# A change to a kernel

A Trainium2 kernel in raw Bass. Each change is traced through the code before it is run; then its result is given, and at the end why.

## The inputs

From the reference program:

~~~python
D_MODEL = 2048
BATCH = 1
SEQ = 256
DEPTH = 1
DEC_BATCH = 8
DEC_SEQ = 8
PAST_LEN = 256
PAGE_SIZE = 128
HEAD_DIM = 128
NSA_HEADS = 8
NSA_KV_HEADS = 2
NSA_GROUP = NSA_HEADS // NSA_KV_HEADS
CMP_LEN = 32
CMP_STRIDE = 16
SEL_BLOCK = 64
SEL_TOP_N = 16
WINDOW = 512
FORCE_BONUS = 1.0e4
MOBA_HEADS = 4
MOBA_BLOCK = 256
MOBA_TOP_K = 3
MEM_HEADS = 4
N_MEM = 256
NSA_Q_BLOCK = 64
MOBA_Q_BLOCK = 32
NSA_WIDTH = NSA_HEADS * HEAD_DIM
NSA_KV_WIDTH = NSA_KV_HEADS * HEAD_DIM
MOBA_WIDTH = MOBA_HEADS * HEAD_DIM
MEM_WIDTH = MEM_HEADS * HEAD_DIM
N_BRANCH = 3
IN_SPLITS = (NSA_WIDTH, 2 * NSA_KV_WIDTH, 2 * NSA_KV_WIDTH, 2 * NSA_KV_WIDTH, 3 * NSA_HEADS, NSA_WIDTH,
             MOBA_WIDTH, 2 * MOBA_WIDTH, MOBA_WIDTH, MEM_WIDTH, MEM_WIDTH, N_BRANCH * D_MODEL)
IN_WIDTH = sum(IN_SPLITS)
RMS_EPS = 1e-6
NEG_INF = -1e30
kernel_name = 'hybrid_nsa_moba_memory_step'
_drawn_inputs = setup_inputs
def setup_inputs(seed: int = 0) -> dict:
    key = jax.random.key(seed)
    ks = jax.random.split(key, 24)
    f32 = jnp.float32
    n_pages = PAST_LEN // PAGE_SIZE
    n_pool = (5 * DEC_BATCH * n_pages + 3) // 4
    win_rows = min(WINDOW, PAST_LEN)
    def nrm(k, shape, scale):
        return jax.random.normal(k, shape, f32) * scale
    page_table = jax.random.permutation(ks[0], n_pool)[:DEC_BATCH * n_pages].reshape(DEC_BATCH, n_pages).astype(jnp.int32)
    return {
        'x_prompt': nrm(ks[1], (BATCH, SEQ, D_MODEL), 1.0),
        'x_sample': nrm(ks[2], (DEC_BATCH, DEC_SEQ, D_MODEL), 1.0),
        'cache_cmp_kv': nrm(ks[3], (DEPTH, n_pool, PAGE_SIZE, 2, NSA_KV_HEADS, HEAD_DIM), 1.0),
        'cache_sel_kv': nrm(ks[4], (DEPTH, n_pool, PAGE_SIZE, 2, NSA_KV_HEADS, HEAD_DIM), 1.0),
        'cache_moba_kv': nrm(ks[5], (DEPTH, n_pool, PAGE_SIZE, 2, MOBA_HEADS, HEAD_DIM), 1.0),
        'cache_win_kv': nrm(ks[6], (DEPTH, DEC_BATCH, win_rows, 2, NSA_KV_HEADS, HEAD_DIM), 1.0),
        'cache_mem_kv': nrm(ks[7], (DEPTH, DEC_BATCH, N_MEM, 2, MEM_HEADS, HEAD_DIM), 1.0),
        'page_table': page_table,
        'mem_prompt': nrm(ks[8], (BATCH, N_MEM, D_MODEL), 1.0),
        'norm_g': 1.0 + nrm(ks[9], (DEPTH, D_MODEL), 0.1),
        'w_in': nrm(ks[10], (DEPTH, D_MODEL, IN_WIDTH), D_MODEL ** -0.5),
        'phi_pos': nrm(ks[11], (DEPTH, 2, CMP_LEN, HEAD_DIM), 0.1),
        'phi_w1': nrm(ks[12], (DEPTH, 2, CMP_LEN, HEAD_DIM, HEAD_DIM), (CMP_LEN * HEAD_DIM) ** -0.5),
        'phi_w2': nrm(ks[13], (DEPTH, 2, HEAD_DIM, HEAD_DIM), HEAD_DIM ** -0.5),
        'mem_norm_g': 1.0 + nrm(ks[14], (DEPTH, D_MODEL), 0.1),
        'w_mem_kv': nrm(ks[15], (DEPTH, D_MODEL, 2 * MEM_WIDTH), D_MODEL ** -0.5),
        'w_br_nsa': nrm(ks[16], (DEPTH, NSA_WIDTH, D_MODEL), NSA_WIDTH ** -0.5),
        'w_br_moba': nrm(ks[17], (DEPTH, MOBA_WIDTH, D_MODEL), MOBA_WIDTH ** -0.5),
        'w_br_mem': nrm(ks[18], (DEPTH, MEM_WIDTH, D_MODEL), MEM_WIDTH ** -0.5),
        'w_out': nrm(ks[19], (DEPTH, D_MODEL, D_MODEL), D_MODEL ** -0.5),
        'final_norm_g': 1.0 + nrm(ks[20], (D_MODEL,), 0.1),
    }
def setup_inputs(seed=0):
    import zlib
    import numpy as np
    out = dict(_drawn_inputs(seed))
    spreads = {}
    factors = {'phi_pos': 5.805}
    for name, (base, spread) in spreads.items():
        noise = np.random.default_rng([zlib.crc32(name.encode()), seed]).standard_normal(out[name].shape)
        drawn = base * np.exp(spread * noise) if base else spread * noise
        out[name] = jnp.asarray(drawn.astype(out[name].dtype))
    for name, factor in factors.items():
        out[name] = (out[name] * factor).astype(out[name].dtype)
    return out
~~~

## The kernel

This version passes the check below. Parts that the changes do not touch are left out, as marked.

~~~python
import numpy as np
import concourse.bass as bass
from concourse import mybir
from contextlib import ExitStack
P = 128
D_MODEL, SEQ, DEC_BATCH, DEC_SEQ, PAST, PAGE = 2048, 256, 8, 8, 256, 128
HD, NSA_H, GROUPS, MOBA_H, MEM_H, N_MEM = 128, 8, 2, 4, 4, 256
REP = NSA_H // GROUPS
CMP_LEN, CMP_STRIDE = 32, 16
N_CMP = SEQ // CMP_STRIDE - 1
EPS = 1e-6
NEG = -1e30
KB = D_MODEL // P
# ... lines 14 to 17 left out
KEYS_S = PAST + DEC_SEQ
SEQS = DEC_BATCH + 1
SCALE = HD ** -0.5
W_CMP, W_SEL, W_WIN, W_GN = 1024, 1536, 2048, 2560
W_ZN, W_QB, W_KB, W_ZB, W_QM, W_ZM, W_GM = 2584, 3608, 4120, 5144, 5656, 6168, 6680
NG = 3 * NSA_H
J_K, J_MEM, J_CMP, J_Q, J_PHI, J_V, J_Z, J_G0, J_MRG, J_OUT, J_END = 0, 4, 8, 10, 16, 20, 24, 32, 40, 64, 72
# ... lines 25 to 31 stand in the diff
i32 = mybir.dt.int32
ALU = mybir.AluOpType
ACT = mybir.ActivationFunctionType
AX = mybir.AxisListType.X
class Chain:
    def __init__(self, eng, sem):
        self.eng, self.sem, self.n, self.reg, self.per, self.at = eng, sem, 0, None, 0, 0
# ... lines 39 to 44 left out
    def add(self, ins):
# ... lines 46 to 50 left out
    def link(self, ins):
        self.wait(self.add(ins))
    def settle(self):
        self.n, self.at = self.n + self.at, 0
def build(nc, A):
    ctx = ExitStack()
    with ctx:
# ... lines 58 to 67 left out
        def fixed(name, shape, dt=f32):
            t = at(name, shape, dt, top[0])
            top[0] += -(-4 * int(np.prod(shape[1:])) // 32) * 32
            return t
# ... lines 72 to 76 left out
        ident = fixed("ident", [P, P])
        ones = fixed("ones", [P, P])
# ... lines 79 to 89 left out
        st = fixed("st", [P, 16])
# ... lines 91 to 173 left out
        bt = fixed("bt", [P, 3, TOK])
        top[0] = Z_
        y_t = fixed("y_t", [P, KB, TOK])
        y_out = fixed("y_out", [P, 2, KB, HALF])
        y_sq = fixed("y_sq", [P, 2, TOK])
        y_ss = fixed("y_ss", [P, TOK])
# ... lines 180 to 185 stand in the diff
        vnew_dram = nc.dram_tensor("vnew_scratch", [N_SMP, 8 * P], f32, kind="Internal").ap()
        def two(name):
            return [sem(f"{name}{u}") for u in range(2)]
        raw_ready, hi_ready, lo_ready, mm_done, w_free = [two(n) for n in ("raw_ready", "hi_ready", "lo_ready", "mm_done", "w_free")]
        v_out, g12_rdy = two("v_out"), two("g12_rdy")
        m_in, raw1_in = [[sem(f"{name}{n}") for n in range(4)] for name in ("m_in", "raw1_in")]
# ... lines 192 to 194 left out
        (gains_in, ones_rdy, wg0_rdy, hi1_rdy, lo1_rdy, x_squared, m_squared, x_summed, m_summed, ss_done, rms_v, rms_r, hi_x, lo_x, hi_m, lo_m, gn_in, gn_rdy, gn_done, gn_copied,
         consts_in, g_turned, g_tanh, g_rows, pages_in, cmp_in, cmp_in2, c_hi_rdy, c_lo_rdy, c_half, mem_back, pos_in, own_cmp, hid_x, hid_e, hid_rdy, kc_done,
         kc_rdy, im_v, im_r, im_rdy, v_turned, v_rows_rdy, kv_out, gate_wr, gate_rd, vnew_wr, win_wr) = [sem(n) for n in (
             "gains_in ones_rdy wg0_rdy hi1_rdy lo1_rdy x_squared m_squared x_summed m_summed ss_done rms_v rms_r hi_x lo_x hi_m lo_m gn_in gn_rdy gn_done gn_copied "
             "consts_in g_turned g_tanh g_rows pages_in cmp_in cmp_in2 c_hi_rdy c_lo_rdy c_half mem_back pos_in own_cmp hid_x hid_e hid_rdy kc_done "
             "kc_rdy im_v im_r im_rdy v_turned v_rows_rdy kv_out gate_wr gate_rd vnew_wr win_wr").split()]
        (s_ready, vc_rdy, max_rdy, exp_done, p_ready, pt_ready, pt_copied, o_ready, o_copied, z_rdy, z_tanh, z_done, g0_rdy,
         smp_saved, pt_win_copied) = [sem(n) for n in ("s_ready vc_rdy max_rdy exp_done p_ready pt_ready pt_copied o_ready "
                                        "o_copied z_rdy z_tanh z_done g0_rdy smp_saved pt_win_copied").split()]
        (b_staged, kt_in, vs_in, bs_ready, bvc_rdy, bmax_rdy, bexp_done, bp_ready, bpt_ready, bpt_copied, brow_ready,
# ... lines 205 to 213 stand in the diff
        def one(t, idx, n=TOK, first=0):
            return t[:, bass.ds(idx, 1), first:first + n].rearrange("p a c -> p (a c)")
        def positions(half):
            return slice(0, CMP_STRIDE) if half is None else slice(half * CMP_STRIDE // 2, (half + 1) * CMP_STRIDE // 2)
        def raw_blocks(c, q0, q1, half):
            return cmp_t[:, c, q0:q1, :].rearrange("p q (g s n) -> p (q g) s n", g=PAGES, s=CMP_STRIDE)[:, :, positions(half), :]
# ... lines 220 to 233 left out
        def _(sp):
            def weight_tile(u, j):
                sp.wait_ge(lo_ready[u], j + 1)
                sp.dma_start(raw[:, u, :, :].rearrange("p k c -> p (k c)"),
                             A["stream"][bass.ds(j * 2 + u, 1), :, :].rearrange("a p c -> p (a c)")
                             ).then_inc(raw_ready[u], 16)
            def weight_tiles(j0, j1):
                with sp.Fori(j0, j1) as j:
                    for u in range(2):
                        weight_tile(u, j)
            def memory_rows(n):
                sp.dma_start(m_t[:, 4 * n:4 * n + 4, :], A["m_t"][:, 4 * n:4 * n + 4, :]).then_inc(m_in[n], 16)
            def page_of(b, n):
                return sp.value_load(pages[0:1, b * PAGES + n:b * PAGES + n + 1], min_val=0, max_val=A["n_pool"] - 1)
            def compression_page(b, n):
                page = page_of(b, n)
                for c in range(2):
                    sp.dma_start(cmp_t[:, c, 2 * b:2 * b + 2, n * PAGE:(n + 1) * PAGE],
                                 A["cmp_pages"][bass.ds(page, 1), c, :, :, :].rearrange("a p g r -> p (a g) r")).then_inc(cmp_in if b < FIRST_SEQS else cmp_in2, 16)
            for u in range(2):
                sp.sem_inc(raw_ready[u], 16)
            for n, (k0, k1) in enumerate(HEAD):
                sp.dma_start(raw[:, 0, k0:k1, :].rearrange("p k c -> p (k c)"), A["stream"][0, :, k0 * P:k1 * P]).then_inc(raw0_in[n], 16)
                if n:
                    sp.dma_start(x_t[:, (k0 + k1) // 2:k1, :], A["x_t"][:, (k0 + k1) // 2:k1, :]).then_inc(x_in[n], 16)
            for n in range(4):
                sp.dma_start(raw[:, 1, 4 * n:4 * n + 4, :].rearrange("p k c -> p (k c)"),
                             A["stream"][1, :, 4 * n * P:(4 * n + 4) * P]).then_inc(raw1_in[n], 16)
            sp.wait_ge(mm_done[0], 2)
# ... lines 263 to 268 left out
            for u in range(2):
                sp.wait_ge(mm_done[u], J_MEM + 5)
            sp.wait_ge(pages_in, 16)
# ... lines 272 to 277 left out
            sp.wait_ge(lo_ready[1], J_V + 1)
            for n in range(4):
                sp.dma_start(raw[:, 1, 4 * n:4 * n + 4, :].rearrange("p k c -> p (k c)"),
                             A["stream"][2 * J_V + 1, :, 4 * n * P:(4 * n + 4) * P]).then_inc(v_raw_in[n], 16)
            sp.sem_inc(raw_ready[1], 16)
            weight_tiles(J_V + 1, J_Z + 1)
            weight_tile(0, J_Z + 1)
            def load_keys(b):
                for n in range(PAGES):
                    page = page_of(b, n)
                    sp.dma_start(kt_nsa[:, 0:2, n * PAGE:(n + 1) * PAGE],
                                 A["sel_k"][bass.ds(page, 1)].rearrange("a p g r -> p (a g) r")).then_inc(kt_in, 16)
                    sp.dma_start(kt_moba[:, :, n * PAGE:(n + 1) * PAGE],
                                 A["moba_k"][bass.ds(page, 1)].rearrange("a p g r -> p (a g) r")).then_inc(kt_in, 16)
                sp.dma_start(kt_nsa[:, 2:4, 0:PAST], A["win_k"][b]).then_inc(kt_in, 16)
                sp.dma_start(kt_mem[:], A["mem_k"][b]).then_inc(kt_in, 16)
            def load_values(b):
                for n in range(PAGES):
                    page = page_of(b, n)
                    sp.dma_start(vs_sel[:, n, :], A["sel_v"][bass.ds(page, 1)].rearrange("a p c -> p (a c)")).then_inc(vs_in, 16)
                    sp.dma_start(vs_moba[:, n, :], A["moba_v"][bass.ds(page, 1)].rearrange("a p c -> p (a c)")).then_inc(vs_in, 16)
                sp.dma_start(vs_win[:], A["win_v"][b].rearrange("n p c -> p n c")).then_inc(vs_in, 16)
                sp.dma_start(vs_mem[:], A["mem_v"][b].rearrange("n p c -> p n c")).then_inc(vs_in, 16)
                sp.dma_start(vs_new[0:DEC_SEQ, :], vnew_dram[b * DEC_SEQ:(b + 1) * DEC_SEQ, :]).then_inc(vs_in, 16)
            for i in range(NSA_H):
                weight_tile(1, J_Z + i + 1)
                if i == NSA_H - 1:
                    sp.wait_ge(o_ready, NSA_H)
                    sp.wait_ge(vnew_wr, 16)
                    sp.wait_ge(new_zero, 1)
                    load_values(0)
                weight_tile(0, J_Z + i + 2)
                if i == NSA_H - 2:
                    sp.wait_ge(s_ready, 3 * NSA_H)
                    sp.wait_ge(kv_out, 32)
                    sp.wait_ge(smp_saved, 2)
                    load_keys(0)
                if i == NSA_H - 1:
                    sp.wait_ge(bs_ready, 3)
                    load_keys(1)
            for b in range(DEC_BATCH):
                weight_tile(1, J_G0 + b + 1)
                if b + 1 < DEC_BATCH:
                    sp.wait_ge(brow_ready, b + 1)
                    load_values(b + 1)
                weight_tile(0, J_G0 + b + 2)
                if b + 2 < DEC_BATCH:
                    sp.wait_ge(bs_ready, 3 * (b + 2))
# ... lines 326 to 335 stand in the diff
                pool.sem_inc(v_out[u], 16)
            pool.wait_ge(x_in[3], 32)
            pool.dma_start(w_gn[:], A["w_gn"]).then_inc(gn_in, 16)
            pool.dma_start(fold[:], A["fold"]).then_inc(gn_in, 16)
            pool.wait_ge(mm_done[1], 4)
            pool.dma_start(pages[:], A["page_table"]).then_inc(pages_in, 16)
            for dst, name in ((w_phi2, "phi_w2"), (dist, "dist"), (mask_cmp, "mask_cmp"),
                              (vis_cmp, "vis_cmp"), (slopes, "slopes"), (ident, "ident")):
                pool.dma_start(dst[:], A[name]).then_inc(consts_in, 16)
# ... lines 345 to 359 left out
            pool.dma_start(cmp_t[:, :, 2 * SEQS, :], A["phi_pos"]).then_inc(pos_in, 16)
            for u in range(2):
                pool.wait_ge(w_free[u], J_CMP + 2 + 1)
            pool.dma_start(A["mem_out"][0:4].rearrange("t p c -> p t c"), kv_t[:, 12:16, 0:N_MEM]).then_inc(kv_out, 16)
            pool.dma_start(A["kv_out"][0:12].rearrange("t p c -> p t c"), kv_t[:, 0:12, :]).then_inc(kv_out, 16)
# ... lines 365 to 376 left out
            for dst, name in ((bias_nsa, "bias_nsa"), (bias_moba, "bias_moba")):
                pool.dma_start(dst[:], A[name]).then_inc(bias_in, 16)
# ... lines 379 to 391 left out
            for n in range(DEC_BATCH):
                pool.wait_ge(mm_done[1], J_MRG + 2 * n + 2)
                pool.dma_start(A["win_old"][n], A["cache_win"][n]).then_inc(win_wr, 16)
            for u in range(2):
                pool.wait_ge(mm_done[u], J_OUT + 1)
            pool.dma_start(y_t[:], A["x_t"]).then_inc(y_in, 16)
            pool.wait_ge(mrg_rdy, KB)
            nc.gpsimd.memset(y_ss[:], 0.0).then_inc(y_sums, 1)
            with pool.Fori(0, KB // 2 - 1) as k:
                for u in range(2):
                    pool.wait_ge(w_free[u], k + (J_OUT + 2))
# ... lines 403 to 408 stand in the diff
                pool.wait_ge(v_out[u], 16 * 7)
        @block.scalar
        def _(act):
            def split_hi(u, j):
                act.wait_ge(raw_ready[u], j * 16 + 16)
                act.wait_ge(mm_done[u], j + 1)
                nc.scalar.activation(w_hi[:, u], raw[:, u], ACT.Copy).then_inc(hi_ready[u], 1)
            act.sem_inc(v_rows_rdy, 2)
            act.dma_start(gains[:], A["gains"]).then_inc(gains_in, 16)
            for n, (k0, k1) in enumerate(HEAD):
                last = (k0 + k1) // 2 if n else k1
                act.dma_start(x_t[:, k0:last, :], A["x_t"][:, k0:last, :]).then_inc(x_in[n], 16)
            act.sem_inc(x_in[0], 16)
            def high_part(hi, x, gain, k0, k1, done):
                for kb in range(k0, k1):
                    nc.scalar.activation(hi[:, kb, :], x[:, kb, :], ACT.Identity, scale=gains[:, gain, kb:kb + 1]).then_inc(done, 1)
# ... lines 425 to 427 left out
            nc.scalar.activation(st[:, 15:16], ones[:, 0:1], ACT.Identity)
            act.wait_ge(gains_in, 16)
            def first_high(n):
                act.wait_ge(raw1_in[n], 16)
                nc.scalar.activation(w_hi[:, 1, 4 * n:4 * n + 4], raw[:, 1, 4 * n:4 * n + 4], ACT.Copy).then_inc(hi1_rdy, 1)
            for n, (k0, k1) in enumerate(HEAD):
                act.wait_ge(x_in[n], 32)
                high_part(h_hi, x_t, 0, k0, k1, hi_x)
# ... lines 436 to 456 left out
            nc.scalar.activation(inv[:], rt[:, 0, :], ACT.Sqrt).then_inc(rms_r, 1)
# ... lines 458 to 463 left out
            nc.scalar.activation(inv_m[:], rt[:, 0, 0:N_MEM], ACT.Sqrt).then_inc(rms_r, 1)
            act.wait_ge(im_v, 1)
            nc.scalar.activation(st[:, 10:12], st[:, 8:10], ACT.Sqrt).then_inc(im_r, 1)
            act.wait_ge(g_turned, 1)
            nc.scalar.activation(gate_rows[:], P0[:, 0:384].rearrange("p (n c) -> p n c", c=P)[:, :, 0:NG],
                                 ACT.Tanh, scale=0.5).then_inc(g_tanh, 1)
            def turned_v(u, n, idx, m, new):
# ... lines 471 to 474 left out
                nc.scalar.activation(v_rows[:, :, bass.ds(idx * P, P)],
                                     tb[:, 0:256].rearrange("p (n d) -> p n d", n=2), ACT.Copy).then_inc(v_rows_rdy, 1)
                act.dma_start(A["kv_out"][bass.ds(m + 12, 1)].rearrange("a p c -> p (a c)"), v_tmp[:, u, :]).then_inc(v_out[u], 16)
# ... lines 478 to 486 left out
            for n in range(2):
                nc.scalar.activation(mem_rows[:, n, :], (S2, OB)[n][:], ACT.Copy, scale=st[:, 10 + n:11 + n]).then_inc(v_rows_rdy, 2)
            act.wait_ge(v_rows_rdy, 2 + 4)
            for n in range(2):
                act.dma_start(A["memv_out"][n * P:(n + 1) * P], mem_rows[:, n, :]).then_inc(v_out[n], 16)
# ... lines 492 to 495 left out
            def cmp_high(c, q0, q1, half=None):
                src, dst = raw_blocks(c, q0, q1, half), high_blocks(q0, q1, half)
                nc.scalar.activation(dst, src, ACT.Copy).then_inc(c_hi_rdy, 1)
# ... lines 499 to 508 left out
            def hidden_tanh(c):
                act.wait_ge(hid_x, c + 1)
                nc.scalar.activation(he[:, c, 0:270], hx[:, c, 0:270], ACT.Tanh, scale=0.5).then_inc(hid_e, 1)
# ... lines 512 to 524 left out
            for n in range(4):
                act.wait_ge(v_raw_in[n], 16)
                nc.scalar.activation(w_hi[:, 1, 4 * n:4 * n + 4], raw[:, 1, 4 * n:4 * n + 4], ACT.Copy).then_inc(v_hi_rdy, 1)
# ... lines 528 to 533 left out
            def softmax_rows(p, n, bias):
                nc.scalar.activation(p, p, ACT.Exp, bias=bias, accum_out=sums[:, n:n + 1]).then_inc(exp_done, 1)
# ... lines 536 to 550 left out
            def sample_exps(b):
                act.wait_ge(bmax_rdy, b * 3 + 1)
                nc.scalar.activation(pb_nsa[:, 0:KEYS_S], pb_nsa[:, 0:KEYS_S], ACT.Exp, bias=nmx[:, 0:1], accum_out=sums[:, 0:1]).then_inc(bexp_done, 1)
# ... lines 554 to 556 left out
                nc.scalar.activation(pb_moba[:, 0:KEYS_S], pb_moba[:, 0:KEYS_S], ACT.Exp, bias=nmx[:, 2:3], accum_out=sums[:, 2:3]).then_inc(bexp_done, 1)
                act.wait_ge(bmax_rdy, b * 3 + 3)
                nc.scalar.activation(pb_mem[:], S2[:, 0:N_MEM], ACT.Exp, bias=nmx[:, 3:4], accum_out=sums[:, 3:4]).then_inc(bexp_done, 1)
            def z_tanh_tile(u, i):
# ... lines 561 to 564 left out
                nc.scalar.activation(z_tmp[:], z_t[:, i * 2 + u, :], ACT.Tanh, scale=0.5).then_inc(z_tanh, 1)
# ... lines 566 to 569 left out
            for i in range(NSA_H):
                act.wait_ge(pt_ready, i * 3 + 2)
                nc.scalar.activation(pt_ab[:, 1, :], P1[:], ACT.Copy).then_inc(pt_win_copied, 1)
                z_tanh_tile(0, i)
                act.wait_ge(o_ready, i + 1)
                nc.scalar.activation(o_t[:, i, 0:SEQ], OB[:, 0:SEQ], ACT.Copy)
                nc.scalar.activation(o_t[:, i + NSA_H, 0:SEQ], OB[:, SEQ:2 * SEQ], ACT.Copy).then_inc(o_copied, 1)
# ... lines 577 to 581 left out
            def gate0_tile(u, b):
                split_hi(u, b + (J_G0 + 1))
                act.wait_ge(w_free[u], b + (J_G0 + 2))
                nc.scalar.activation(g0_t[:, b * 2 + u, :], g0_t[:, b * 2 + u, :], ACT.Tanh, scale=0.5).then_inc(g0_rdy, 1)
            for b in range(DEC_BATCH):
# ... lines 587 to 590 left out
                nc.scalar.activation(o_win[:], OB[:, 64:P], ACT.Copy).then_inc(bo_copied, 1)
                nc.scalar.activation(o_t[:, NSA_H:HEADS, SEQ + b * DEC_SEQ:SEQ + (b + 1) * DEC_SEQ],
                                     OB[:, P:3 * P].rearrange("p (h t) -> p h t", t=32)[:, :, 0:DEC_SEQ], ACT.Copy).then_inc(bo_copied, 1)
                gate0_tile(1, b)
            def oz_high(h0, h1):
                for h in range(h0, h1):
                    act.wait_ge(oz_rdy, h + 1)
                    nc.scalar.activation(oz_hi[:, h, :], oz[:, h % 2, :], ACT.Copy).then_inc(oz_hi_rdy, 1)
            oz_high(0, 4)
            for k in range(KB // 2):
                for br in range(2):
                    for u in range(2):
                        split_hi(u, k * 3 + (J_MRG + br + 1))
                        act.wait_ge(w_free[u], k * 3 + (J_MRG + br + 2))
                        nc.scalar.activation(g12[:, u, br, :], g12[:, u, br, :], ACT.Tanh, scale=0.5).then_inc(g12_rdy[u], 1)
                        if k == 0 and br * 2 + u < 3:
                            oz_high(4 + 4 * (br * 2 + u), 8 + 4 * (br * 2 + u))
                for u in range(2):
                    split_hi(u, k * 3 + (J_MRG + 3))
                    act.wait_ge(mrg_rdy, k * 2 + u + 1)
                    nc.scalar.activation(mrg_hi[:, k * 2 + u, :], bt[:, 0, :], ACT.Copy).then_inc(mrg_hi_rdy, 1)
            def gained_block(kb):
                act.wait_ge(w_free[kb % 2], kb // 2 + (J_OUT + 2))
                nc.scalar.activation(y_out[:, :, kb, :], y_t[:, kb, :].rearrange("p (h c) -> p h c", h=2), ACT.Copy,
                                     scale=gains[:, 2, kb:kb + 1]).then_inc(y_gained, 1)
            def gained_half(u, h):
                kb = KB - 2 + u
                act.wait_ge(y_put, 2 * h + u + 1)
                nc.scalar.activation(y_out[:, h, kb, :], y_t[:, kb, h * HALF:(h + 1) * HALF], ACT.Copy, scale=gains[:, 2, kb:kb + 1]).then_inc(y_gained, 1)
            def squared_half(h):
                act.wait_ge(y_put, 2 * h + 1)
                nc.scalar.activation(y_last[:, 2 * h, :], y_t[:, KB - 2, h * HALF:(h + 1) * HALF], ACT.Square).then_inc(y_squared, 1)
            nc.scalar.activation(st[:, 14:15], ones[:, 0:1], ACT.Sqrt)
            for k in range(KB // 2 - 1):
                for u in range(2):
                    split_hi(u, k + (J_OUT + 1))
                    if k:
# ... lines 628 to 639 stand in the diff
            def split_lo(u, j):
                dve.wait_ge(hi_ready[u], j + 1)
                nc.vector.tensor_tensor(w_lo[:, u], raw[:, u], w_hi[:, u].bitcast(f32), ALU.subtract).then_inc(lo_ready[u], 1)
            for u in range(2):
                dve.sem_inc(lo_ready[u], 1)
                dve.sem_inc(w_free[u], 1)
            dve.sem_inc(hi_ready[0], 1)
            dve.sem_inc(lo_ready[0], 1)
            dve.sem_inc(mrg_lo_rdy, 1)
            nc.vector.memset(ones[:], 1.0).then_inc(ones_rdy, 1)
            def root_input(n, total, v_sem):
                nc.vector.tensor_scalar(rt[:, 0, 0:n], total, 1.0 / D_MODEL, EPS, ALU.mult, ALU.add).then_inc(v_sem, 1)
            def inverse_root(n, out, r_sem, count):
                v, t, y = rt[:, 0, 0:n], rt[:, 1, 0:n], out[:, 0:n]
                dve.wait_ge(r_sem, count)
                ch.link(nc.vector.reciprocal(y, y))
                ch.link(nc.vector.tensor_tensor(t, y, y, ALU.mult))
                ch.link(nc.vector.tensor_tensor(t, t, v, ALU.mult))
                ch.link(nc.vector.tensor_scalar(t, t, -0.5, 1.5, ALU.mult, ALU.add))
                ch.link(nc.vector.tensor_tensor(y, y, t, ALU.mult))
            def low_part(lo, x, hi, gain, k0, k1, ready, done):
                for kb in range(k0, k1):
                    dve.wait_ge(ready, kb + 1)
# ... lines 663 to 667 left out
            def gained(w, kbs, width):
                g = gains[:, 0, kbs].unsqueeze(2).to_broadcast([P, kbs.stop - kbs.start, width])
# ... lines 670 to 674 left out
            def add_quarter(sq, n, squared, summed):
                dve.wait_ge(squared, n + 1)
                nc.vector.tensor_tensor(sq[:, 0:4], sq[:, 0:4], sq[:, 4 * n:4 * n + 4], ALU.add).then_inc(summed, 1)
                dve.wait_ge(summed, n)
            def add_last(sq, total, summed):
                nc.vector.tensor_tensor(sq[:, 0:2], sq[:, 0:2], sq[:, 2:4], ALU.add).then_inc(summed, 1)
                dve.wait_ge(summed, 4)
                nc.vector.tensor_tensor(total, sq[:, 0, :], sq[:, 1, :], ALU.add).then_inc(summed, 1)
# ... lines 683 to 723 left out
            nc.vector.tensor_tensor(v_tmp[:, 0, :], P0[:, 0:TOK], inv[:], ALU.mult).then_inc(gn_copied, 1)
# ... lines 725 to 736 left out
            nc.vector.tensor_scalar(st[:, 8:10], P1[:, N_MEM:N_MEM + 2], 1.0 / D_MODEL, EPS, ALU.mult, ALU.add).then_inc(im_v, 1)
# ... lines 738 to 744 left out
            nc.vector.scalar_tensor_tensor(y, t, 1.5, y, ALU.add, ALU.mult).then_inc(im_rdy, 1)
            ch.settle()
            dve.wait_ge(g_tanh, 1)
            nc.vector.tensor_scalar(gate_rows[:], gate_rows[:], 0.5, 0.5, ALU.mult, ALU.add).then_inc(g_rows, 1)
# ... lines 749 to 752 left out
            for k in range(2):
                for u in range(2):
                    dve.wait_ge(mm_done[u], J_MEM + 2 + k)
                    nc.vector.tensor_tensor(kv_t[:, 12 + 2 * k + u, 0:N_MEM], ((S0, S1), W)[k][u][:, 0:N_MEM], inv_m[:], ALU.mult).then_inc(w_free[u], 1)
                    split_lo(u, J_MEM + 1 + k)
            def value_tile(u, j, m, n, scale):
                dve.wait_ge(mm_done[u], j + 2)
                dve.wait_ge(v_out[u], m * 16 + 16)
                nc.vector.tensor_tensor(v_tmp[:, u, 0:n], W[u][:, 0:n], scale[:, 0:n], ALU.mult).then_inc(w_free[u], 1)
# ... lines 762 to 776 left out
            def query_tile(u, j, slot):
                dve.wait_ge(mm_done[u], j + 2)
                nc.vector.scalar_tensor_tensor(slot, W[u][:, 0:TOK], SCALE, inv[:], ALU.mult, ALU.mult).then_inc(w_free[u], 1)
# ... lines 780 to 793 left out
            def hidden_in(c):
# ... lines 795 to 799 left out
                nc.vector.scalar_tensor_tensor(rows, second[:, 0:288].rearrange("p (q n) -> p q n", n=CMP_STRIDE)[:, :, 1:CMP_STRIDE],
                                               st[:, c:c + 1], rows, ALU.add, ALU.add).then_inc(hid_x, 1)
# ... lines 802 to 835 left out
            def prompt_softmax(i):
# ... lines 837 to 849 left out
                if i % REP == 0:
                    nc.vector.tensor_copy(vc_g[0:N_CMP, :], S1[0:N_CMP, 384:512]).then_inc(vc_rdy, 1)
# ... lines 852 to 877 left out
            def sample_softmax(b):
# ... lines 879 to 882 left out
                nc.vector.tensor_scalar_mul(nmx[:, 0:1], st[:, 2:3], -1.0).then_inc(bmax_rdy, 1)
# ... lines 884 to 886 left out
                nc.vector.tensor_scalar_mul(nmx[:, 2:3], st[:, 3:4], -1.0).then_inc(bmax_rdy, 1)
# ... lines 888 to 922 left out
            def z_gated(u, i):
                slot = z_t[:, i * 2 + u, :]
                dve.wait_ge(z_tanh, i * 2 + (u + 1))
                nc.vector.scalar_tensor_tensor(slot, z_tmp[:], 1.0, slot, ALU.add, ALU.mult).then_inc(z_done, 1)
            for i in range(NSA_H):
                dve.wait_ge(pt_ready, i * 3 + 1)
                nc.vector.tensor_copy(pt_ab[:, 0, :], P0[:]).then_inc(pt_copied, 1)
# ... lines 930 to 945 left out
            def gate0_scaled(u, b):
                dve.wait_ge(mm_done[u], b + (J_G0 + 2))
                nc.vector.tensor_tensor(g0_t[:, b * 2 + u, :], W[u][:, 0:TOK], inv[:], ALU.mult).then_inc(w_free[u], 1)
            dve.wait_ge(z_done, HEADS)
            for b in range(DEC_BATCH):
                dve.wait_ge(bpt_ready, b * 3 + 1)
                nc.vector.tensor_copy(ptb[0][:].rearrange("p n c -> p (n c)"), P0[:, 0:384]).then_inc(bpt_copied, 1)
                dve.wait_ge(bpt_ready, b * 3 + 2)
                nc.vector.tensor_copy(ptb[1][:].rearrange("p n c -> p (n c)"), P1[:, 0:384]).then_inc(bpt_copied, 1)
# ... lines 955 to 964 left out
                nc.vector.tensor_tensor(o_t[:, 0:NSA_H, SEQ + b * DEC_SEQ:SEQ + (b + 1) * DEC_SEQ],
                                        OB[:, 0:64].rearrange("p (h t) -> p h t", t=DEC_SEQ),
                                        o_win[:].rearrange("p (h t) -> p h t", t=DEC_SEQ), ALU.add).then_inc(bo_copied, 1)
                gate0_scaled(1, b)
                split_lo(1, b + (J_G0 + 1))
            def oz_split(h0, h1):
                for h in range(h0, h1, 2):
                    for u in range(2):
                        if h:
                            dve.wait_ge(oz_lo_rdy, h + u - 1)
                        nc.vector.scalar_tensor_tensor(oz[:, u, :], o_t[:, h + u, :], 0.5, z_t[:, h + u, :], ALU.mult,
                                                       ALU.mult).then_inc(oz_rdy, 1)
                    for u in range(2):
                        dve.wait_ge(oz_hi_rdy, h + u + 1)
                        nc.vector.tensor_tensor(oz_lo[:, h + u, :], oz[:, u, :], oz_hi[:, h + u, :].bitcast(f32),
                                                ALU.subtract).then_inc(oz_lo_rdy, 1)
# ... lines 981 to 983 left out
            for k in range(KB // 2):
                for br in range(2):
                    for u in range(2):
                        dve.wait_ge(mm_done[u], k * 3 + (J_MRG + br + 2))
                        nc.vector.tensor_tensor(g12[:, u, br, :], W[u][:, 0:TOK], inv[:], ALU.mult).then_inc(w_free[u], 1)
# ... lines 989 to 991 left out
                for u in range(2):
                    banks = ((S0, S1, S2), (P0, P1, OB))[u]
# ... lines 994 to 996 left out
                    dve.wait_ge(mrg_lo_rdy, k * 2 + (u + 1))
                    nc.vector.scalar_tensor_tensor(bt[:, 0, :], g0_t[:, k * 2 + u, :], 1.0, banks[0][:, 0:TOK], ALU.add, ALU.mult)
                    ch.link(nc.vector.scalar_tensor_tensor(bt[:, 1, :], g12[:, u, 0, :], 1.0, banks[1][:, 0:TOK], ALU.add, ALU.mult))
                    nc.vector.scalar_tensor_tensor(bt[:, 2, :], g12[:, u, 1, :], 1.0, banks[2][:, 0:TOK], ALU.add,
                                                   ALU.mult).then_inc(w_free[u], 1)
                    ch.link(nc.vector.tensor_tensor(bt[:, 0, :], bt[:, 0, :], bt[:, 1, :], ALU.add))
                    dve.wait_ge(w_free[u], k * 3 + (J_MRG + 4))
                    nc.vector.tensor_tensor(bt[:, 0, :], bt[:, 0, :], bt[:, 2, :], ALU.add).then_inc(mrg_rdy, 1)
                    split_lo(u, k * 3 + (J_MRG + 3))
                    dve.wait_ge(mrg_hi_rdy, k * 2 + (u + 1))
                    nc.vector.tensor_tensor(mrg_lo[:, k * 2 + u, :], bt[:, 0, :], mrg_hi[:, k * 2 + u, :].bitcast(f32),
                                            ALU.subtract).then_inc(mrg_lo_rdy, 1)
            def out_block(u, k):
                dve.wait_ge(mm_done[u], k + (J_OUT + 2))
                nc.vector.scalar_tensor_tensor(one(y_t, k * 2 + u), W[u][:, 0:TOK], 0.5, one(y_t, k * 2 + u), ALU.mult,
                                               ALU.add).then_inc(w_free[u], 1)
            split_lo(0, J_OUT + 1)
            dve.wait_ge(y_in, 16)
# ... lines 1015 to 1021 left out
            def half_added(u, h):
                slot = y_t[:, KB - 2 + u, h * HALF:(h + 1) * HALF]
                bk = ((P0, P1), (S2, OB))[h][u]
                ch.link(nc.vector.scalar_tensor_tensor(slot, bk[:, 0:HALF], 0.5, slot, ALU.mult, ALU.add))
                return nc.vector.scalar_tensor_tensor(slot, bk[:, HALF:TOK], 0.5, slot, ALU.mult, ALU.add)
            def low_added(u):
                slot = y_t[:, KB - 2 + u, :]
                return nc.vector.scalar_tensor_tensor(slot, W[u][:, 0:TOK], 0.5, slot, ALU.mult, ALU.add)
            def rest_summed(h):
                dve.wait_ge(y_sums, 2 * KB - 3)
                dve.wait_ge(y_squared, h + 1)
                return nc.vector.tensor_tensor(y_sum[:, h, :], y_ss[:, h * HALF:(h + 1) * HALF], y_last[:, 2 * h, :], ALU.add)
            def last_square(h):
                slot = y_t[:, KB - 1, h * HALF:(h + 1) * HALF]
                dve.wait_ge(y_put, 2 * h + 2)
# ... lines 1037 to 1061 stand in the diff
            low_added(0).then_inc(y_put, 1)
            dve.wait_ge(y_half, 3)
            ch.link(half_added(1, 0))
            ch.link(rest_summed(0))
            dve.wait_ge(y_half, 4)
# ... lines 1067 to 1073 stand in the diff
            scaled(0)
            rest_summed(1).then_inc(y_pres, 1)
            dve.wait_ge(y_half, 6)
# ... lines 1077 to 1088 stand in the diff
            for u in range(2):
                pe.sem_inc(mm_done[u], 1)
            def part(u, j, hi, lo, n, kbs, out=None, first=0, last=KB - 1, spare=False):
                if kbs[0] == 0:
                    pe.wait_ge(lo_ready[u], j + 2)
                    if not spare:
                        pe.wait_ge(w_free[u], j + 1)
                out = W[u] if out is None else out
# ... lines 1097 to 1103 left out
            def turn_value(u, n, blocks):
                pe.wait_ge(v_rows_rdy, n + 1)
                for m, first in enumerate((0, P, TOK - P)[:blocks]):
                    mm = nc.tensor.transpose((P0, P1)[u][:, m * P:(m + 1) * P], v_tmp[:, u, first:first + P], ident[:])
                mm.then_inc(v_turned, 1)
            pe.wait_ge(ones_rdy, 1)
            for n in range(16):
                nc.tensor.matmul(P1[:, 0:P], ones[:], ones[:], start=True, stop=True)
            for n, (k0, k1) in enumerate(HEAD):
                pe.wait_ge(x_in[n], 32)
                pe.wait_ge(wg0_rdy, n + 1)
                for kb in range(k0, k1):
                    mm = nc.tensor.matmul(W[0][:, 0:TOK], raw[:, 0, kb, :], x_t[:, kb, :], start=(kb == 0), stop=(kb == KB - 1))
            mm.then_inc(mm_done[0], 1)
            for kb in range(KB):
# ... lines 1119 to 1121 left out
                nc.tensor.matmul(W[1][:, 0:TOK], w_hi[:, 1, kb, :], h_hi[:, kb, :], start=(kb == 0), stop=False)
                nc.tensor.matmul(W[1][:, 0:TOK], w_hi[:, 1, kb, :], h_lo[:, kb, :], start=False, stop=False)
                mm = nc.tensor.matmul(W[1][:, 0:TOK], w_lo[:, 1, kb, :], h_hi[:, kb, :], start=False, stop=(kb == KB - 1))
            mm.then_inc(mm_done[1], 1)
            pe.wait_ge(gn_rdy, 1)
            for m in range(4):
                for n in range(4):
                    mm = nc.tensor.matmul(P0[NGP * n:NGP * n + NGP, 0:TOK], w_gn[:, 4 * m + n, :], x_t[:, 4 * m + n, :],
                                          start=(m == 0), stop=(m == 3))
            mm.then_inc(gn_done, 1)
            part(0, 1, h_hi, h_lo, TOK, ALL, S0, spare=True)
            part(1, 1, h_hi, h_lo, TOK, ALL, S1, spare=True)
            pe.wait_ge(x_summed, 5)
            nc.tensor.matmul(P1[:, 0:TOK], ones[:], x_ss[:], start=True, stop=True).then_inc(ss_done, 1)
# ... lines 1136 to 1142 left out
            for n in range(2):
                nc.tensor.matmul(P1[:, N_MEM + n:N_MEM + n + 1], m_ss[:, n * P:(n + 1) * P], ones[:, 0:1], start=True, stop=True)
            nc.tensor.matmul(P1[:, 0:N_MEM], ones[:], m_ss[:], start=True, stop=True).then_inc(ss_done, 1)
            pe.wait_ge(gn_copied, 1)
            for m, first in enumerate((0, P, TOK - P)):
                mm = nc.tensor.matmul(P0[:, m * P:m * P + NGP], v_tmp[:, 0, first:first + P], fold[:], start=True, stop=True)
# ... lines 1149 to 1220 left out
            def prompt_scores(i):
                g = i // REP
                flat = kv_t[:].rearrange("p a c -> p (a c)")
                k0 = (g + 4) * TOK
                c0 = N_CMP + P
# ... lines 1226 to 1234 left out
                c1 = P if i < MOBA_H else SEQ
# ... lines 1236 to 1240 left out
            def prompt_turn(i):
# ... lines 1242 to 1254 left out
                else:
                    for kb in range(2):
                        for q in range(2):
                            c0 = P * (kb ^ (1 - q))
# ... lines 1259 to 1381 left out
            for k in range(KB // 2):
# ... lines 1383 to 1385 left out
                for u in range(2):
                    banks = ((S0, S1, S2), (P0, P1, OB))[u]
                    j = k * 3 + (J_MRG + 2)
                    for bk, h0, h1 in ((banks[0], 0, 8), (banks[1], 8, 12), (banks[2], 12, 16)):
                        if k == 0 and u == 0:
                            for h in range(h0, h1, 2):
                                pe.wait_ge(oz_lo_rdy, h + 2)
# ... lines 1393 to 1395 left out
            pe.wait_ge(mrg_lo_rdy, KB)
            part(0, J_OUT, mrg_hi, mrg_lo, TOK, range(0, KB - 1))
            pe.wait_ge(mrg_lo_rdy, KB + 1)
# ... lines 1399 to 1403 left out
            def half_part(u, h, kbs):
                out = ((P0, P1), (S2, OB))[h][u][:, 0:TOK].rearrange("p (n c) -> p n c", n=2)
                for kb in kbs:
                    mm = nc.tensor.matmul(out, w_hi[:, u, kb, :], mrg_both[:, :, kb, h * HALF:(h + 1) * HALF], start=(kb == 0), stop=(kb == KB - 1))
                if kbs[-1] == KB - 1:
                    mm.then_inc(y_half, 1)
            def low_part(u):
                for kb in ALL:
# ... lines 1412 to 1421 stand in the diff
                pe.wait_ge(w_free[u], J_END)
                half_part(u, 0, ALL)
                pe.wait_ge(lo_ready[u], J_END + 1)
                low_part(u)
            half_part(0, 1, range(0, 10))
            pe.wait_ge(y_pres, 1)
            for n, first in enumerate(firsts):
                mm = nc.tensor.matmul(S0[:, n:n + 1], y_sum[:, 0, first:first + P], ones[:, 0:1], start=True, stop=True, skip_group_check=True)
# ... lines 1430 to 1436 stand in the diff
            for n, first in enumerate(firsts):
                nc.tensor.matmul(S0[:, 256 + n:257 + n], y_sum[:, 1, first:first + P], ones[:, 0:1], start=(n == 0), stop=False, skip_group_check=True)
            pe.wait_ge(y_pres, 3)
# ... lines 1440 to 1446 stand in the diff
    a = {k: np.asarray(v) for k, v in inputs.items()}
    n_pool = a["cache_sel_kv"].shape[1]
    def tiles(m, c0, n):
        return m[:, c0:c0 + n * P].reshape(KB, P, n, P).transpose(2, 1, 0, 3).reshape(n, P, KB * P)
    w_in = a["w_in"][0]
    w_br = np.concatenate([a["w_br_nsa"][0], a["w_br_moba"][0], a["w_br_mem"][0]], 0)
# ... lines 1453 to 1486 left out
    x = np.concatenate([a["x_prompt"].reshape(SEQ, D_MODEL), a["x_sample"].reshape(N_SMP, D_MODEL)], 0)
# ... lines 1488 to 1491 left out
    host = {
# ... lines 1493 to 1495 left out
        "m_t": blocks_t(a["mem_prompt"].reshape(N_MEM, D_MODEL)),
# ... lines 1497 to 1512 left out
    A, arrays = {"n_pool": n_pool}, {}
    for name, v in host.items():
        arrays["in_" + name] = np.ascontiguousarray(v)
        A[name] = nc.dram_tensor("in_" + name, v.shape, mybir.dt.from_np(v.dtype), kind="ExternalInput").ap()
    for name, shape in out_shapes.items():
        A[name] = nc.dram_tensor("out_" + name, shape, f32, kind="ExternalOutput").ap()
# ... lines 1519 to 1524 left out
        both = np.stack([kv[:, ks], kv[:, vs]], 1)
# ... lines 1526 to 1535 left out
~~~

## The check

Each version is built for the chip and then run in the instruction-level simulator with its race detector on. The run must end, and the outputs must be finite and agree with the reference within bounds. A version can fail by a data race, a semaphore race, a deadlock, NaN or inf, wrong values, a read of memory that it has not written, or a refusal by the build. The simulator fills memory that was never written with NaN and refuses most reads of bytes that still belong to an earlier tile. The race detector takes semaphore waits and drains, with what follows from them, as order. Queue order serves between TensorE's matmuls and transposes, except in the row-tile case below; on another engine it does not order a compute instruction's write after an earlier compute instruction's read, whatever the distance. It also counts as data races, when nothing orders them, two engines on one PSUM bank and 32-partition quadrant, reads included; two matmuls from different row tiles of one tiling mode into one bank and quadrant; and two Pool instructions in which different Q7 cores both read or both write the same 16 partitions, the cores being counted from each operand's start partition. A wait on an engine's compute instruction covers its earlier compute instructions. Most reads of SBUF or PSUM bytes last written under another tensor's name are refused, padding included.

## Change 1, to the kernel above

~~~diff
--- before.py
+++ after.py
@@ -25,7 +25,8 @@
 NGP = 32
 FIRST_SEQS = 5
 HALF = TOK // 2
-OUT_PARTS = ((0, 0, 2), (0, 2, 6), (0, 6, 8), (0, 8, 12), (0, 12, 16), (1, 0, 4), (1, 4, 8), (1, 8, 12), (1, 12, 14), (1, 14, 16))
+OUT_DVE = ((0, 0, 2), (0, 2, 6), (1, 4, 8), (1, 8, 12), (1, 12, 14), (1, 14, 16))
+OUT_POOL = ((0, 6, 11), (0, 11, 16), (1, 0, 4))
 HEAD = ((0, 2), (2, 4), (4, 8), (8, 12), (12, 16))
 f32 = mybir.dt.float32
 f32r = mybir.dt.float32r
@@ -180,6 +181,7 @@
         y_last = fixed("y_last", [P, 4, HALF])
         y_sum = fixed("y_sum", [P, 2, HALF])
         y_diag = fixed("y_diag", [P, 2, P])
+        y_fac = fixed("y_fac", [P, 2, HALF])
         bank = [ctx.enter_context(nc.psum_tensor(f"bank{n}", [P, 512], f32)) for n in range(8)]
         W, (S0, S1, S2, P0, P1, OB) = bank[:2], bank[2:]
         gate_dram = nc.dram_tensor("gate_scratch", [N_SMP, NG], f32, kind="Internal").ap()
@@ -205,9 +207,9 @@
          brow_copied, bo_ready, bo_copied, pad_zero, new_zero, pc_zero, pb_zero, bias_in) = [
             sem(n) for n in ("b_staged kt_in vs_in bs_ready bvc_rdy bmax_rdy bexp_done bp_ready bpt_ready bpt_copied "
                              "brow_ready brow_copied bo_ready bo_copied pad_zero new_zero pc_zero pb_zero bias_in").split()]
-        (oz_rdy, oz_hi_rdy, oz_lo_rdy, mrg_rdy, mrg_hi_rdy, mrg_lo_rdy, y_in, y_sums, y_half, y_put, y_pres, y_squared, y_ssd, y_v, y_r, y_turned, y_inv, y_gained, y_rdy, y_wr) = [
+        (oz_rdy, oz_hi_rdy, oz_lo_rdy, mrg_rdy, mrg_hi_rdy, mrg_lo_rdy, y_in, y_sums, y_half, y_put, y_pres, y_squared, y_ssd, y_v, y_r, y_turned, y_inv, y_fac_rdy, y_gained, y_rdy, y_rdy_pool, y_wr) = [
             sem(n) for n in ("oz_rdy oz_hi_rdy oz_lo_rdy mrg_rdy mrg_hi_rdy mrg_lo_rdy y_in y_sums y_half y_put y_pres y_squared y_ssd y_v y_r "
-                             "y_turned y_inv y_gained y_rdy y_wr").split()]
+                             "y_turned y_inv y_fac_rdy y_gained y_rdy y_rdy_pool y_wr").split()]
         dve_chain = sem("dve_chain")
         carrier = sem("carrier")
         block = ctx.enter_context(nc.Block())
@@ -326,10 +328,17 @@
                     load_keys(b + 2)
             weight_tile(1, J_MRG + 1)
             weight_tiles(J_MRG + 2, J_END)
-            for n, (h, k0, k1) in enumerate(OUT_PARTS):
-                sp.wait_ge(y_rdy, n + 1)
+            def store(ready, parts, n):
+                h, k0, k1 = parts[n]
+                sp.wait_ge(ready, n + 1)
                 sp.dma_start(A["y_out"][h, :, k0:k1, :], y_out[:, h, k0:k1, :]).then_inc(y_wr, 16)
-            sp.wait_ge(y_wr, 16 * len(OUT_PARTS))
+            for n in range(2):
+                store(y_rdy, OUT_DVE, n)
+            for n in range(2):
+                store(y_rdy_pool, OUT_POOL, n)
+            for n in range(2, len(OUT_DVE)):
+                store(y_rdy, OUT_DVE, n)
+            sp.wait_ge(y_wr, 16 * (len(OUT_DVE) + len(OUT_POOL)))
         @block.gpsimd
         def _(pool):
             for u in range(2):
@@ -403,6 +412,14 @@
                     nc.gpsimd.tensor_tensor(y_sq[:, u, :], one(y_t, k * 2 + u), one(y_t, k * 2 + u), ALU.mult).then_inc(y_sums, 1)
                     pool.wait_ge(y_sums, k * 4 + (2 * u + 2))
                     nc.gpsimd.tensor_tensor(y_ss[:], y_ss[:], y_sq[:, u, :], ALU.add).then_inc(y_sums, 1)
+            def scaled(n):
+                h, k0, k1 = OUT_POOL[n]
+                out = y_out[:, h, k0:k1, :]
+                pool.wait_ge(y_gained, KB if h == 0 else KB + 2)
+                pool.wait_ge(y_fac_rdy, h + 1)
+                nc.gpsimd.tensor_tensor(out, out, y_fac[:, h, :].unsqueeze(1).to_broadcast([P, k1 - k0, HALF]), ALU.mult).then_inc(y_rdy_pool, 1)
+            for n in range(len(OUT_POOL)):
+                scaled(n)
             pool.wait_ge(win_wr, 16 * DEC_BATCH)
             pool.wait_ge(kv_out, 32)
             for u in range(2):
@@ -628,12 +645,21 @@
                         gained_block(2 * k - 2 + u)
             for kb in range(KB - 4, KB - 2):
                 gained_block(kb)
+            def factor_out(h):
+                act.wait_ge(y_inv, 2 * h + 1)
+                nc.scalar.activation(y_fac[:, h, :], (S1, P1)[h][:, 0:HALF], ACT.Copy).then_inc(y_fac_rdy, 1)
             for h in range(2):
                 squared_half(h)
+                if h:
+                    factor_out(0)
                 gained_half(0, h)
                 gained_half(1, h)
-                act.wait_ge(y_v, h + 1)
-                nc.scalar.activation(st[:, 3:5], st[:, 0:2], ACT.Sqrt).then_inc(y_r, 1)
+                act.wait_ge(y_ssd, h + 1)
+                nc.scalar.activation(st[:, 3:5], S0[:, 256 * h:256 * h + 2], ACT.Sqrt, scale=1.0 / D_MODEL, bias=st[:, 13:14]).then_inc(y_r, 1)
+            factor_out(1)
+            act.wait_ge(y_rdy_pool, 3)
+            h, k0, k1 = OUT_POOL[2]
+            act.dma_start(A["y_out"][h, :, k0:k1, :], y_out[:, h, k0:k1, :]).then_inc(y_wr, 16)
         @block.vector
         def _(dve):
             ch = Chain(dve, dve_chain)
@@ -1037,25 +1063,26 @@
                 return nc.vector.tensor_tensor(y_last[:, 2 * h + 1, :], slot, slot, ALU.mult)
             v, y, t = st[:, 0:2], st[:, 3:5], st[:, 6:8]
             def mean(h):
-                dve.wait_ge(y_ssd, h + 1)
                 nc.vector.tensor_scalar(v, S0[:, 256 * h:256 * h + 2], 1.0 / D_MODEL, EPS, ALU.mult, ALU.add).then_inc(y_v, 1)
             def newton(h):
                 dve.wait_ge(y_r, h + 1)
                 ch.link(nc.vector.reciprocal(y, y))
+                mean(h)
                 ch.link(nc.vector.scalar_tensor_tensor(t, y, -0.5, y, ALU.mult, ALU.mult))
-                ch.link(nc.vector.tensor_tensor(t, t, v, ALU.mult))
-                ch.link(nc.vector.scalar_tensor_tensor(y, t, 1.5, y, ALU.add, ALU.mult))
+                nc.vector.tensor_scalar(t[:, 0:1], t[:, 0:1], v[:, 0:1], 1.5, ALU.mult, ALU.add)
+                ch.link(nc.vector.tensor_scalar(t[:, 1:2], t[:, 1:2], v[:, 1:2], 1.5, ALU.mult, ALU.add))
                 if h:
                     dve.wait_ge(y_inv, 1)
                 for n in range(2):
-                    nc.vector.tensor_scalar_mul(y_diag[:, n, :], ident[:], st[:, 3 + n:4 + n]).then_inc(y_turned, 1)
+                    nc.vector.tensor_scalar(y_diag[:, n, :], ident[:], y[:, n:n + 1], t[:, n:n + 1], ALU.mult, ALU.mult).then_inc(y_turned, 1)
             def scaled(n):
-                h, k0, k1 = OUT_PARTS[n]
+                h, k0, k1 = OUT_DVE[n]
                 out = y_out[:, h, k0:k1, :]
                 dve.wait_ge(y_gained, KB if h == 0 else KB + 2)
-                dve.wait_ge(y_inv, h + 1)
-                nc.vector.tensor_tensor(out, out, (S1, P0)[h][:, 0:HALF].unsqueeze(1).to_broadcast([P, k1 - k0, HALF]),
+                dve.wait_ge((y_fac_rdy, y_inv)[h], h + 1)
+                nc.vector.tensor_tensor(out, out, (y_fac[:, 0, :], P0[:, 0:HALF])[h].unsqueeze(1).to_broadcast([P, k1 - k0, HALF]),
                                         ALU.mult).then_inc(y_rdy, 1)
+            nc.vector.memset(st[:, 13:14], EPS)
             dve.wait_ge(y_half, 1)
             ch.link(half_added(0, 0))
             dve.wait_ge(y_half, 2)
@@ -1067,7 +1094,6 @@
             low_added(1).then_inc(y_put, 1)
             ch.link(last_square(0))
             nc.vector.tensor_tensor(y_sum[:, 0, :], y_sum[:, 0, :], y_last[:, 1, :], ALU.add).then_inc(y_pres, 1)
-            mean(0)
             newton(0)
             dve.wait_ge(y_half, 5)
             half_added(0, 1).then_inc(y_put, 1)
@@ -1077,12 +1103,8 @@
             half_added(1, 1).then_inc(y_put, 1)
             last_square(1).then_inc(y_pres, 1)
             scaled(1)
-            mean(1)
-            scaled(2)
             newton(1)
-            scaled(3)
-            scaled(4)
-            for n in range(5, len(OUT_PARTS)):
+            for n in range(2, len(OUT_DVE)):
                 scaled(n)
         @block.tensor
         def _(pe):
@@ -1412,10 +1434,10 @@
                     mm = nc.tensor.matmul(W[u][:, 0:TOK], w_lo[:, u, kb, :], mrg_hi[:, kb, :], start=(kb == 0), stop=(kb == KB - 1))
                 mm.then_inc(y_half, 1)
             firsts = (0, HALF - P)
-            def factor_products(h):
+            def factor_products(h, out):
                 for n, (c0, c1) in enumerate(((0, P), (P, HALF))):
                     pe.wait_ge(y_turned, 2 * h + n + 1)
-                    mm = nc.tensor.matmul((S1, P0)[h][:, c0:c1], ones[:], y_diag[:, n, P - (c1 - c0):P], start=True, stop=True)
+                    mm = nc.tensor.matmul(out[:, c0:c1], ones[:], y_diag[:, n, P - (c1 - c0):P], start=True, stop=True)
                 mm.then_inc(y_inv, 1)
             for u in range(2):
                 pe.wait_ge(hi_ready[u], J_END)
@@ -1430,7 +1452,7 @@
             mm.then_inc(y_ssd, 1)
             half_part(0, 1, range(10, KB))
             half_part(1, 1, range(0, 9))
-            factor_products(0)
+            factor_products(0, S1)
             half_part(1, 1, range(9, KB))
             pe.wait_ge(y_v, 1)
             pe.wait_ge(y_pres, 2)
@@ -1440,7 +1462,10 @@
             for n, first in enumerate(firsts):
                 mm = nc.tensor.matmul(S0[:, 256 + n:257 + n], y_last[:, 3, first:first + P], ones[:, 0:1], start=False, stop=True, skip_group_check=True)
             mm.then_inc(y_ssd, 1)
-            factor_products(1)
+            for n in range(5):
+                nc.tensor.matmul(W[0][:, 0:P], ones[:], ones[:], start=True, stop=True)
+            factor_products(1, P0)
+            factor_products(1, P1)
 def kernel(**inputs):
     import concourse.bacc as bacc
     from concourse.bass_utils import run_bass_kernel_spmd
~~~

### Trace

1. The diff, in order.
   - OUT_PARTS becomes OUT_DVE (6) and OUT_POOL (3).
   - `y_fac` [P, 2, 160] is added after `y_diag`.
   - Semaphores `y_fac_rdy` and `y_rdy_pool` are added.
   - SP stores go through `store`, 8 of them, and the final wait is on both lengths.
   - Pool gains `scaled(n)`.
   - ACT gains `factor_out` (S1/P1 to `y_fac`), a Sqrt straight from S0 with bias `st[:, 13:14]`, and one DMA.
   - DVE: `mean` loses its wait and moves into `newton`, whose last product folds into `y_diag`. `scaled` reads `y_fac` or P0, and `st[:, 13:14]` gets a memset.
   - PE: `factor_products` takes `out`, five matmuls go to W[0], and the h=1 factors go to both P0 and P1.

2. Does every output block get written and stored once? Half 0 has 0-2 and 2-6 on DVE, 6-11 and 11-16 on Pool. Half 1 has 0-4 on Pool, then 4-8, 8-12, 12-14, 14-16 on DVE. That is complete and disjoint. SP stores DVE 0, 1, Pool 0, 1, DVE 2..5, which is 8 stores, and ACT stores OUT_POOL[2]. So `y_wr` reaches 9*16 = 144, and SP waits for 16*(6+3) = 144, the full total. Different incrementers cannot satisfy that wait early.

3. `y_fac` takes 2*160*4 = 1280 bytes. The layout above Z_ and the limit are left out. `y_t` and `y_out` take 20480 each, so the growth is small beside that region. It is written late, after PE's first factor matmul. Whether an older tensor shares the bytes cannot be seen. Both halves are written under the name `y_fac` before any read.

4. Is the new bias written before ACT reads it? DVE issues `nc.vector.memset(st[:, 13:14], EPS)` with no increment, ahead of `half_added(0, 0)`. ACT passes `y_put` >= 1, set by a later DVE instruction (`low_added(0)`), before its Sqrt, and a wait covers the engine's earlier ones. `y_ssd` >= 1 also descends from DVE's `y_pres`. Printed ACT uses include columns 14 and 15; other uses of column 13 are not shown. The [P,1] fp32 bias, immediate scale and fp32 PSUM input are legal for ScalarE. The function is sqrt(total/2048 + EPS), as before.

5. S0 now has two reading engines, and the Trainium skill's PSUM page makes even two reads of one bank and quadrant a collision. Half 0: PE sets `y_ssd`=1, ACT reads S0 and sets `y_r`=1. DVE waits for `y_r` >= 1, runs reciprocal, then `mean(0)` reads S0 and sets `y_v`=1. PE waits for `y_v` >= 1 before writing columns 256 and 257. Half 1: `y_ssd`=2 releases ACT, and `y_r`=2 releases `mean(1)`. ACT's read always precedes DVE's, and PE's rewrite follows both. The removed `y_ssd` wait is replaced by `y_r`, which implies it.

6. Newton data order on DVE. `reciprocal` is linked; `mean(h)` writes v unlinked; the next product t = -0.5*y*y is linked, and its wait also covers `mean`. So v is complete when `t[:, 0:1]*v + 1.5` runs. The column-0 instruction is unlinked, but the column-1 link covers it. Then `ident * y * t` gives y*(1.5 - 0.5*v*y*y), the old formula. Two fp32 [P,1] scalars share a dtype, and a pointer scalar with immediate 1.5 is legal.

7. Are y, t, v and `y_diag` overwritten too soon in half 1? ACT's second Sqrt overwrites y and follows `y_ssd` >= 2. PE reached that after `factor_products(0)` waited for `y_turned` 1 and 2, so the half-0 diagonal reads are finished. DVE writes t and v only after `y_r` >= 2, which carries that same order back. `y_diag` is guarded by `dve.wait_ge(y_inv, 1)`. None of these depends on queue order.

8. Factors. `factor_products(0, S1)` makes `y_inv`=1; ACT copies S1 and makes `y_fac_rdy`=1. `factor_products(1, P0)` makes 2 and P1 makes 3. DVE's half 1 waits for `y_inv` >= 2 and reads P0. ACT's `factor_out(1)` waits for 2*1+1 = 3 and reads P1. PE writing P1 while DVE reads P0 uses different banks. The columns cover 0:128 and 128:160; the second uses diagonal columns 96:128 with rows for tokens 32..159, thus tokens 128..159.

9. Can PE overwrite a bank still being read? P1 was last read by `half_added(1, 0)`, which is linked before `y_pres`=1, and P0 by `half_added(0, 0)` likewise. W[0] was read by `low_added(0)`, ahead of the same `y_pres`. PE has waited for `y_pres` >= 3 before the five dummies. `ones` is initialized and nobody reads W[0] later.

10. Cycles? DVE's `newton(0)` needs `y_r`=1; ACT needs `y_put` 1, 2 and `y_ssd`=1, all earlier. DVE then waits for `y_half` 5, which PE gives before factor 0, and makes `y_put`=3. `scaled(0)` waits for `y_fac_rdy`=1. ACT's `squared_half(1)` needs `y_put` 3, already issued, then `y_inv`=1, for which PE needs only `y_turned` 2. DVE continues through `rest_summed(1)`, `y_half` 6, `y_put`=4, `y_pres`=3, `scaled(1)` and `newton(1)`. ACT's `gained_half(1, 1)` gets `y_put` 4, PE gets `y_v`=1 and `y_pres`=3 and sets `y_ssd`=2, and ACT sets `y_r`=2. `y_turned` 3, 4 then release the last factors. Pool's third part gets `y_fac_rdy`=2 and finally ACT's DMA goes. No cycle appears.

11. `y_gained`: blocks 0..11 in the loop, then 12 and 13, make 14. The half-0 parts make 16 and half 1 makes 18. Pool and DVE wait for KB=16 or 18, so ACT's writes precede scaling. ACT's half-1 writes while Pool scales half 0 are disjoint bytes.

12. Pool operands: in-place `y_out` [P, 5, 160] or [P, 4, 160], with a step-0 broadcast of SBUF `y_fac`. None is PSUM, and all start at partition 0, so each Q7 core keeps its own partitions. Each store waits on the producer's own semaphore at n+1 (ACT for 3), so its data is complete.

13. No fault is found. The riskiest access is the shared S0 read by ACT and DVE, closed by `dve.wait_ge(y_r, h + 1)` and by PE's `y_v` wait. What remains open is the unseen placement of `y_fac` and use of `st` column 13. The forecast is a pass.

Verdict before the run: it passes the check (chance of passing: 87 in 100).

### Result

The version passed the check. It also gave the right result on a Trainium2 chip.

## Why change 1 passed

A near version failed with a data race:

~~~text
PsumBankConflict: PSUM bank conflict (core 0): Activation READ(bank2) and the earlier DVE READ(bank2) both use PSUM bank 2, partitions 0-31, and nothing orders them: the earlier instruction is DVE instruction #886 and engine Activation is only synchronized with DVE instructions through #885.
Prior Instruction I-4360 : DVE TensorScalarPtr wait:S[y_ssd]>=1 out=[dt.float32@st_67_set:[[16, 128], [1, 2]]] in=[dt.float32@bank2_set:[[512, 128], [1, 2]], 0.00048828125, 0.000001] op0=AluOpType.mult reverse0=False op1=AluOpType.add reverse1=False apply_transpose=False is_tensor_scalar_addr=False is_scalar_tensor_tensor=False is_tensor_tensor_scan=False negate_second_output=False  update:S[y_v]++1
[cut]
~~~

From that version to this one (the hunks that bear on the fault; 5 others are left out):

~~~diff
--- before.py
+++ after.py
@@ -1064,9 +1064,9 @@
             v, y, t = st[:, 0:2], st[:, 3:5], st[:, 6:8]
             def mean(h):
-                dve.wait_ge(y_ssd, h + 1)
                 nc.vector.tensor_scalar(v, S0[:, 256 * h:256 * h + 2], 1.0 / D_MODEL, EPS, ALU.mult, ALU.add).then_inc(y_v, 1)
             def newton(h):
                 dve.wait_ge(y_r, h + 1)
                 ch.link(nc.vector.reciprocal(y, y))
+                mean(h)
                 ch.link(nc.vector.scalar_tensor_tensor(t, y, -0.5, y, ALU.mult, ALU.mult))
                 nc.vector.tensor_scalar(t[:, 0:1], t[:, 0:1], v[:, 0:1], 1.5, ALU.mult, ALU.add)
@@ -1095,5 +1095,4 @@
             ch.link(last_square(0))
             nc.vector.tensor_tensor(y_sum[:, 0, :], y_sum[:, 0, :], y_last[:, 1, :], ALU.add).then_inc(y_pres, 1)
-            mean(0)
             newton(0)
             dve.wait_ge(y_half, 5)
@@ -1105,5 +1104,4 @@
             last_square(1).then_inc(y_pres, 1)
             scaled(1)
-            mean(1)
             newton(1)
             for n in range(2, len(OUT_DVE)):
~~~

The easiest place to break is S0, which is `bank2`. ACT's `Sqrt` now reads it directly, and DVE's `mean` reads it too. Here ACT reads after `act.wait_ge(y_ssd, h + 1)` and increments `y_r`. DVE reads only inside `newton`, after `dve.wait_ge(y_r, h + 1)` and the linked reciprocal. PE writes columns 256 and 257 only after `pe.wait_ge(y_v, 1)`, so both half-0 reads are over by then.

In the near version `mean` stood before `newton` with its own `dve.wait_ge(y_ssd, h + 1)`. One PE increment then released both readers. The message shows this pair: a DVE `TensorScalarPtr` with `wait:S[y_ssd]>=1` on `bank2`, and an Activation READ synchronized only through DVE #885, one short of #886. The rule is in the message and the PSUM skill page: two engines on one bank and quadrant collide, reads included.

Change 1 also keeps ACT and DVE apart on the factors. Half 0 is read from S1 by ACT only, DVE taking `y_fac`. Half 1 is read by ACT from P1 and by DVE from P0. The near version's lines for the factors are not among the printed hunks, and its message names only `bank2`.

The trace in hindsight. The forecast was right. Step 5 decided it: it names the two-reader hazard on S0 and closes it with `y_r` and `y_v`. Step 8 has DVE read P0 and ACT read P1, different banks. Recounted: `y_wr` 9 × 16 = 144, `y_gained` 14, 16, 18, and `y_fac` 2 × 160 × 4 = 1280 bytes all stand. Step 3 (placement of `y_fac`) and step 4 (other users of `st` column 13) rested on left-out lines. The simulator pass settles both for its own checks, and the given chip result was also right.

To carry over. When a change lets a second engine read a PSUM bank and quadrant, even only to read it, check that one reader's wait descends from the other reader's increment. A shared wait on the producer's semaphore orders neither.
